# A change to a kernel

A Trainium2 kernel in raw Bass. Each change is traced through the code before it is run; then its result is given, and at the end why.

## The inputs

From the reference program:

~~~python
D_MODEL = 1024
BATCH = 1
SEQ = 256
DEPTH = 4
CHUNK = 64
QBLOCK = 128
ROPE_THETA = 10000.0
NORM_EPS = 1e-6
N_MIXERS = 3
A_HEADS = 8
A_QK_DIM = 64
A_V_DIM = 2 * A_QK_DIM
A_WIDTH = A_HEADS * A_V_DIM
A_QK_WIDTH = A_HEADS * 2 * A_QK_DIM
A_IN = 2 * A_QK_WIDTH + A_WIDTH + A_WIDTH
B_WIDTH = D_MODEL
B_CONV = 31
B_IN = 3 * B_WIDTH
C_HEADS = 8
C_NOPE = 128
C_ROPE = 64
C_QK = C_NOPE + C_ROPE
C_V = 128
C_Q_LORA = 256
C_KV_LORA = 128
C_WIDTH = C_HEADS * C_V
C_IN = C_Q_LORA + C_KV_LORA + C_ROPE + C_WIDTH
N_A = (DEPTH + 2) // 3
N_B = (DEPTH + 1) // 3
N_C = DEPTH // 3
DEPTH_2 = 2
N_EVEN = (DEPTH_2 + 1) // 2
N_ODD = DEPTH_2 // 2
N_Q_HEADS = 8
N_KV_HEADS = 2
HEAD_DIM = 64
Q_GROUP = N_Q_HEADS // N_KV_HEADS
WINDOW = 128
ATTN_BLOCK = 128
ALIBI_MAX = 8.0
CONV_WIDTH_B = D_MODEL // 2
CONV_GROUPS_B = 8
CONV_K_B = 3
Q_DIM = N_Q_HEADS * HEAD_DIM
KV_DIM = N_KV_HEADS * HEAD_DIM
EVEN_IN = Q_DIM + 2 * KV_DIM + 3 * CONV_WIDTH_B
EVEN_MIX = Q_DIM + CONV_WIDTH_B
def setup_inputs(seed=0):
    out = dict(first_inputs(seed))
    for name, value in second_inputs(seed + 1).items():
        if name != "x":
            out[name + "_2"] = value
    return out
def setup_inputs(seed=0):
    import zlib
    import numpy as np
    out = dict(_drawn_inputs(seed))
    spreads = {}
    factors = {'a_norm_g': 3.728,
     'a_q_norm_g': 4.632,
     'a_k_norm_g': 5.767,
     'a_sub_norm_g': 5.764,
     'b_norm_g': 5.924,
     'b_b_in': 8.0,
     'b_conv_b': 8.0,
     'b_ln_g': 8.0,
     'b_ln_b': 8.0,
     'c_norm_g': 5.523,
     'c_cq_norm_g': 8.0,
     'c_ckv_norm_g': 8.0,
     'c_q_norm_g': 8.0,
     'c_k_norm_g': 7.915,
     'norm_mix_2': 3.826,
     'norm_ffn_2': 21.504,
     'hy_q_gain_2': 64.0,
     'hy_k_gain_2': 64.0,
     'hy_sinks_2': 43.152,
     'rg_conv_b_2': 30.162,
     'rg_gate_a_b_2': 64.0,
     'rg_gate_x_b_2': 64.0}
    for name, (base, spread) in spreads.items():
        noise = np.random.default_rng([zlib.crc32(name.encode()), seed]).standard_normal(out[name].shape)
        drawn = base * np.exp(spread * noise) if base else spread * noise
        out[name] = __import__('jax').numpy.asarray(drawn.astype(out[name].dtype))
    for name, factor in factors.items():
        out[name] = (out[name] * factor).astype(out[name].dtype)
    return out
~~~

## The kernel

This version passes the check below. Parts that the changes do not touch are left out, as marked.

~~~python
from contextlib import ExitStack
import numpy as np
import concourse.bass as bass
from concourse import mybir
ALU = mybir.AluOpType
ACT = mybir.ActivationFunctionType
F32 = mybir.dt.float32
F32R = mybir.dt.float32r
I32 = mybir.dt.int32
U32 = mybir.dt.uint32
AX = mybir.AxisListType.X
P = 128
SEQ = 256
TILES = SEQ // P
D = 1024
# ... lines 16 to 18 left out
A_HEADS, A_QK, A_V = 8, 64, 128
# ... lines 20 to 22 left out
C_HEADS, C_NOPE, C_ROPE, C_V = 8, 128, 64, 128
# ... lines 24 to 26 left out
H_HEADS, H_KV_HEADS, H_DIM = 8, 2, 64
# ... lines 28 to 36 left out
N_EXPERTS = 8
# ... lines 38 to 40 left out
ITEMS = 16
# ... lines 42 to 53 left out
N_ROWS = 64
# ... lines 55 to 64 left out
N_SPREAD = SPREAD["a_lam_q1"][0]
def columns(inputs):
    rows = np.zeros((N_ROWS, D), np.float32)
# ... lines 68 to 73 stand in the diff
    half = A_QK // 2
    inverse = (1.0 / (np.float32(10000.0) ** (np.arange(0, A_QK, 2, dtype=np.float32) / np.float32(A_QK)))).astype(np.float32)
    angle = np.arange(SEQ, dtype=np.float32)[:, None] * inverse[None, :]
    cos, sin = np.cos(angle).astype(np.float32), np.sin(angle).astype(np.float32)
# ... lines 78 to 81 left out
    parts = {
# ... lines 83 to 85 left out
        "cos": by_tile(np.concatenate([cos, cos], axis=1)),
        "sin": by_tile(np.concatenate([-sin, sin], axis=1)),
        "back": np.where((back >= 0) & (back < H_WINDOW), back, np.float32(1e33)),
        "before": np.triu(np.ones((P, P), np.float32), 1),
# ... lines 90 to 95 stand in the diff
        at[name] = (col, a.shape[1])
        col += a.shape[1]
    return np.ascontiguousarray(np.concatenate(list(parts.values()), axis=1).astype(np.float32)), at
# ... lines 99 to 102 left out
        self.at = {}
        self.order = {}
# ... lines 105 to 109 left out
        self.at[name] = (ring + n % 4, n // 4)
        self.order[name] = len(self.order)
# ... lines 112 to 114 left out
        bank, use = self.at[before]
        self.at[name] = (bank, use + 1)
class Steps:
    def __init__(self, eng, sem):
        self.eng, self.sem, self.done = eng, sem, 0
    def link(self, instruction):
        self.done = self.done + 1
        instruction.then_inc(self.sem, 1)
        self.eng.wait_ge(self.sem, self.done)
# ... lines 124 to 127 left out
    order = []
    for n, u in enumerate(A_FIRST):
        order += [("product", 2 * u), ("product", 2 * u + 1)]
        before = A_FIRST[n - 1]
# ... lines 132 to 143 left out
    order = []
# ... lines 145 to 158 left out
    kind, u, half, t = piece
# ... lines 160 to 165 left out
    order = []
# ... lines 167 to 214 left out
    order = []
# ... lines 216 to 228 left out
    order = []
# ... lines 230 to 242 left out
    first, last = [("gates", h) for h in range(4)], [("gates", h) for h in range(4, R_HEADS)]
    return [("x", 0), ("x", 1), ("x", 2)] + first + [("x", 3), ("y", 0)] + last + [("y", 1), ("y", 2), ("y", 3)]
def ffn_order():
    order = []
# ... lines 247 to 256 left out
    order = [one for one in order if one not in early]
    at = order.index(("down", FF_STEPS - 2, 1))
    return order[:at] + early + order[at:]
def moe_order():
    last = FF_STEPS - 1
    order = []
    for j in range(FF_STEPS + 1):
        if j < FF_STEPS:
            order += [("gate", j)]
        if 1 <= j <= last:
            order += [("turn", j - 1)]
        if j < FF_STEPS:
# ... lines 269 to 276 stand in the diff
            order += [("down first", last - 1), ("turn", last), ("down second", last - 1)]
        elif j >= 1:
            order += [("down", j - 1)]
    return order
DOWN = {"down": (0, 1), "down first": (0,), "down second": (1,)}
# ... lines 282 to 288 stand in the diff
    def norm(n):
        for i in range(2 if n in RAW_NORMS else 0, 4):
            banks.plan(("norm", n, i), parts=n != 1)
    def a_attention(layer):
        for kind, i in a_attention_order():
# ... lines 294 to 306 left out
        for kind, i in h_order() + h_attention_order():
# ... lines 308 to 328 left out
        for kind, i in c_order() + c_attention_order():
# ... lines 330 to 350 left out
        for kind, i in order:
# ... lines 352 to 356 left out
    for kind, i in b_order():
# ... lines 358 to 370 left out
    for kind, j, t in ffn_order():
# ... lines 372 to 375 left out
    for kind, i in r_order():
# ... lines 377 to 383 left out
    banks.plan("token logits")
    banks.plan("places")
    banks.plan("totals")
# ... lines 387 to 393 stand in the diff
    for i in range(2):
        banks.plan(("moe", "scatter", i), Banks.LONG)
    for i in range(2):
        banks.again(("moe", "scatter", 2 + i), ("moe", "expert", i))
# ... lines 398 to 400 left out
    def __init__(self, src, shape, last, step, plain=False):
        self.src, self.shape, self.last, self.step, self.plain = src, shape, last, step, plain
# ... lines 403 to 406 left out
def plan_granules(w, banks):
    granules, first = [], {}
    halves = 0
    def rows(a, c0, c1, col, n):
# ... lines 411 to 420 left out
        last = (layer, kind, 2 * u + 1) if half == 1 else halves
# ... lines 422 to 425 left out
    def whole(a, col, n, last, plain=False):
# ... lines 427 to 431 left out
        first[layer] = len(granules)
# ... lines 433 to 503 left out
    for before, granule in zip(granules, granules[1:]):
# ... lines 505 to 512 left out
    def rearrange(self, pattern, **sizes):
        return Parts(self.high.rearrange(pattern, **sizes), self.low.rearrange(pattern, **sizes))
class Buffers:
    pass
class Core:
    def __init__(self, nc, ctx, w, consts, const_at, out, banks, plan):
        self.nc, self.w, self.consts, self.out = nc, w, consts, out
        self.banks = banks
# ... lines 521 to 523 left out
        def sb(name, shape, dtype=F32):
            return ctx.enter_context(nc.sbuf_tensor(name, shape, dtype))
        def sem(name):
            return ctx.enter_context(nc.semaphore(name))
# ... lines 528 to 533 left out
        self.hT = Parts(sb("hT_high", [P, KC, SEQ], F32R), sb("hT_low", [P, KC, SEQ], F32R))
        self.yT = Parts(sb("yT_high", [P, KC, SEQ], F32R), sb("yT_low", [P, KC, SEQ], F32R))
        self.const = sb("const", [P, consts.shape[1]])
        self.spread = sb("spread", [P, N_SPREAD])
# ... lines 538 to 545 stand in the diff
        self.best = sb("best", [P, TILES, 8], U32)
        self.carved = 0
        def const(name):
            col, n = const_at[name]
            return self.const[:, col:col + n]
        self.ident, self.before, self.ones, self.mean = const("ident"), const("before"), const("ones"), const("mean")
# ... lines 552 to 557 stand in the diff
        def small(n):
            nonlocal at
            at += n
            return self.small[:, at - n:at]
# ... lines 562 to 566 left out
        self.first_sums, self.second_sums = small(2 * GROUP), small(2)
        self.out_eps = small(2 * GROUP)
        self.decay, self.negdecay = small(KC), small(KC)
        self.soft = [small(KC) for _ in range(6)]
# ... lines 571 to 580 stand in the diff
        self.sink_exp = small(4)
        self.out_ms, self.out_rstd = small(2 * GROUP), small(2 * GROUP)
        self.logits = small(TILES * 8)
        self.sorted = small(TILES * 8)
        self.first = small(TILES * 2)
        self.gap, self.both = small(TILES), small(TILES)
        self.share = small(TILES * 2)
        self.chosen = small(TILES * N_EXPERTS).rearrange("p (t e) -> p t e", t=TILES)
        self.weight = small(TILES * N_EXPERTS).rearrange("p (t e) -> p t e", t=TILES)
        self.place = small(2 * TILES * N_EXPERTS).rearrange("p (s t e) -> p s t e", s=2, t=TILES)
        self.over = small(5 * 8)
        self.one_hot = small(2 * TILES * N_EXPERTS).rearrange("p (t k e) -> p t k e", t=TILES, k=2)
# ... lines 593 to 609 left out
        self.filled = [sem(f"filled_{i}") for i in range(8)]
        self.freed = [sem(f"freed_{i}") for i in range(8)]
        self.own = {e: sem(f"{e}_own") for e in ("act", "dve", "pool")}
# ... lines 613 to 621 left out
        self.gathered = sem("gathered")
# ... lines 623 to 665 left out
        self.r_root_ready = sem("r_root_ready")
        self.r_mixed = sem("r_mixed")
        self.r_gated = sem("r_gated")
# ... lines 669 to 677 stand in the diff
        self.rows_scaled = sem("rows_scaled")
        self.scattered = sem("scattered")
        self.x_back = sem("x_back")
# ... lines 681 to 697 left out
    def bank(self, name):
        return self.psum[:, self.banks.at[name][0], :]
    def take(self, pe, name, more=0):
        b, use = self.banks.at[name]
        if use > 0:
            pe.wait_ge(self.freed[b], use + more)
    def fill(self, matmul, name):
        matmul.then_inc(self.filled[self.banks.at[name][0]], 1)
    def wait_filled(self, eng, name, more=0):
        b, use = self.banks.at[name]
        eng.wait_ge(self.filled[b], use + 1 + more)
    def release(self, instruction, name):
        instruction.then_inc(self.freed[self.banks.at[name][0]], 1)
    def wait_released(self, eng, name, more=0):
        b, use = self.banks.at[name]
        eng.wait_ge(self.freed[b], use + 1 + more)
    def wait_part(self, eng, name, more=0):
# ... lines 715 to 722 left out
    def column(self, name, c, row=0):
# ... lines 724 to 735 left out
def sync_weights(k, sp):
    for t in range(TILES):
        sp.dma_start(k.x[:, t, :], k.w["x"][0].rearrange("(t p) d -> p t d", p=P)[:, t, :]).then_inc(k.x_landed[t], 16)
    sp.dma_start(k.const[:, 0:k.first_const], k.consts[:, 0:k.first_const]).then_inc(k.const_landed, 16)
    for g, granule in enumerate(k.granules):
        if g == 1:
            sp.dma_start(k.const[:, k.first_const:], k.consts[:, k.first_const:]).then_inc(k.rest_landed, 16)
            sp.dma_start(k.spread[:, :], k.w["spread"][:, 0:N_SPREAD].broadcast_to([P, N_SPREAD])).then_inc(k.spread_landed, 16)
# ... lines 744 to 778 left out
def split(k, eng, slot, raw_slot, n, number):
# ... lines 780 to 782 left out
    else:
        eng.wait_ge(k.high_ready, number + 1)
        eng.tensor_tensor(low, raw, high.bitcast(F32), ALU.subtract).then_inc(k.low_ready, 1)
def split_first_piece(k, eng, g):
# ... lines 787 to 789 left out
    for c in range(4):
# ... lines 791 to 793 left out
        else:
# ... lines 795 to 798 left out
            eng.tensor_tensor(low, raw, high.bitcast(F32), ALU.subtract).then_inc(k.first_low if c < 3 else k.low_ready, 1)
# ... lines 800 to 815 left out
        last = pe.matmul(out, lhs[:, c, :], rhs[:, c, :], start=start and c == 0, stop=stop and c == chunks - 1)
# ... lines 817 to 823 left out
def rope_tables(k, v, steps, tables, gain, tile_tables=True):
# ... lines 825 to 831 left out
    steps = k.engine_steps["dve"]
# ... lines 833 to 884 left out
def half_squares(k, act, layer, half):
    for t in range(TILES):
        k.wait_released(act, (layer, "out", 2 * half + t))
        place = 2 * half + t
        last = act.activation(k.h[:, t, 512 * half:512 * (half + 1)], k.x[:, t, 512 * half:512 * (half + 1)], ACT.Square,
                              scale=float(D) ** -0.5, accum_out=k.half_ms[:, place:place + 1])
# ... lines 891 to 906 left out
def first_rows_squares(k, act, layer):
    for i in (0, 2):
        k.wait_released(act, (layer, "out", i))
    act.activation(k.h[:, 0, :], k.x[:, 0, :], ACT.Square, scale=float(D) ** -0.5, accum_out=k.ms[:, 0:1]).then_inc(k.tile_squares, 1)
# ... lines 911 to 918 left out
        if k.banks.order[name] not in k.added:
# ... lines 920 to 926 left out
    at, layer = tiled_at(n), x_from[0][0]
# ... lines 928 to 949 left out
    at, steps = tiled_at(n), k.engine_steps["pool"]
# ... lines 951 to 959 left out
    at = tiled_at(n)
# ... lines 961 to 975 left out
def norm_scalar(k, act, n, x_from):
# ... lines 977 to 984 left out
    if n == 0:
        act.wait_ge(k.x_landed[0], 16)
        act.activation(k.h[:, 0, :], k.x[:, 0, :], ACT.Square, scale=float(D) ** -0.5, accum_out=k.ms[:, 0:1]).then_inc(k.ms_ready, 1)
# ... lines 988 to 1060 left out
        steps = k.engine_steps["pool"]
# ... lines 1062 to 1091 left out
    n, done = k.normed
# ... lines 1093 to 1096 left out
    n, done = k.high_normed
# ... lines 1098 to 1100 left out
def products(k, pe, names, g, lhs, kc, n, first=0, halves=2, ready=None, turn=None):
# ... lines 1102 to 1151 left out
        last = channel_half(k, pe, name, g, half)
# ... lines 1153 to 1163 left out
        last = pe.matmul(out, w.high[:, c, :], k.hT.low[:, c, :], start=False, stop=(c == KC - 1))
# ... lines 1165 to 1190 left out
ATTENTIONS = {"a0": 0, "c": 1, "a1": 2, "h": 3}
WEIGHTED = {"a0": 0, "a1": 1}
SCORE_SCALE = {"c": C_QK ** -0.5, "h": H_DIM ** -0.5}
# ... lines 1194 to 1220 left out
    first = 8 * (2 * (head // 4) + t) + 2 * (head % 4) + m
    return k.q_root[:, first:first + n]
STAGED = {"a0": (8, 0), "c": (12, 12), "a1": (16 + 8, 16), "h": (28, 28)}
GROUP_MS = {"a0": 0, "c": 8, "a1": 26, "h": 34}
Q_EPS = A_QK * EPS
def a_piece(k, pe, layer, piece):
    kind, u, half, t = piece
# ... lines 1228 to 1242 left out
    last = one_pass(pe, k.bank(name), lhs.low, w.high, False, half == 1)
# ... lines 1244 to 1251 left out
    for kind, i in a_order():
# ... lines 1253 to 1267 left out
def a_attention_tensor(k, pe, j, b):
    layer = f"a{j}"
    probs, weights, turned = attention_buffers(k)
    base = ITEMS * ATTENTIONS[layer]
    pe.wait_ge(k.late_keys_ready, 3)
    for step, i in a_attention_order():
# ... lines 1274 to 1294 left out
        if step == "values":
# ... lines 1296 to 1301 left out
            place = A_V * (i % GROUP)
# ... lines 1303 to 1316 left out
    for kind, i in a_order():
        name = (layer, kind, i)
        bank = k.bank(name)
# ... lines 1320 to 1357 left out
def a_attention_scalar(k, act, j, b):
    layer = f"a{j}"
    probs, weights, turned = attention_buffers(k)
    base = ITEMS * ATTENTIONS[layer]
    for s in range(ITEMS + 5):
        for i in A_EVICT.get(s, ()):
            a_evict(k, act, layer, b, i)
        if s < ITEMS:
            t, head = item(s)
            e = keys_of(t)
            act.wait_ge(k.lowest_ready, base + s + 1)
            low = k.lowest.rearrange("p (s m) -> p s m", s=2)[:, s % 2, :]
            name = (layer, "scores", s)
            place = s % (2 * GROUP)
# ... lines 1372 to 1382 left out
        if s >= 6 and (s - 6) % GROUP == 0 and g < 4:
            k.wait_filled(act, (layer, "values", g))
            bank = k.bank((layer, "values", g))
            for h in range(GROUP):
                place = GROUP * (g % 2) + h
# ... lines 1388 to 1393 left out
        if s >= 8 and (s - 8) % GROUP == 0:
# ... lines 1395 to 1397 left out
            act.activation(k.yT.high[:, GROUP * half:GROUP * (half + 1), P * t:P * (t + 1)], src, ACT.Copy,
                           scale=k.column("a_sub_norm_g", 0, j)).then_inc(k.part_ready, 1)
# ... lines 1400 to 1402 left out
def a_attention_vector(k, v, j, b):
    layer = f"a{j}"
    steps = k.engine_steps["dve"]
    probs, weights, turned = attention_buffers(k)
    base = ITEMS * ATTENTIONS[layer]
    for s in range(ITEMS + 5):
# ... lines 1409 to 1418 left out
        if 0 <= i < ITEMS:
            e, slot = keys_of(item(i)[0]), i % 2
            place = i % (2 * GROUP)
# ... lines 1422 to 1430 left out
        if s >= 7 and (s - 7) % GROUP == 0 and g < 4:
# ... lines 1432 to 1439 left out
            for h in range(GROUP):
                place, cols = GROUP * (g % 2) + h, slice(A_V * h, A_V * (h + 1))
# ... lines 1442 to 1449 left out
            v.sem_inc(k.staged, 1)
# ... lines 1451 to 1466 left out
def a_vector(k, v, j):
    b, layer = a_buffers(k, j), f"a{j}"
    steps = k.engine_steps["dve"]
    v.wait_ge(k.tables_ready, TABLES[layer])
    def reduce(i):
# ... lines 1472 to 1474 left out
        v.tensor_reduce(k.group_ms[:, 8 * (i % 4):8 * (i % 4 + 1)], b.squares2[:, i % 2, :].rearrange("p (g d) -> p g d", g=8),
                        AX, ALU.add).then_inc(k.group_ms_ready, 1)
# ... lines 1477 to 1537 left out
    steps = k.engine_steps["pool"]
# ... lines 1539 to 1592 left out
        last = pe.matmul(out, w[:, c, P * half:P * (half + 1)], b.hT[:, c, :], start=(c == 0), stop=(c == KC - 1))
# ... lines 1594 to 1605 left out
    for kind, i in b_order():
# ... lines 1607 to 1627 left out
        last = pe.matmul(k.bank(("b", "sum"))[:, 0:SEQ], k.mean, b.conv[:, c, :], start=(c == 0), stop=(c == KC - 1))
# ... lines 1629 to 1635 left out
        last = pe.matmul(k.bank(("b", "squares"))[:, 0:SEQ], k.mean, b.squares[:, c, :], start=(c == 0), stop=(c == KC - 1))
# ... lines 1637 to 1647 left out
        kind, pair = B_PRODUCTS[i]
# ... lines 1649 to 1692 left out
def b_vector(k, v):
    b = b_buffers(k)
    steps = k.engine_steps["dve"]
# ... lines 1696 to 1719 left out
    def tap_of(c, tap, out, begin):
        window, weight = b.padded[:, c, tap:tap + SEQ], k.column("b_conv_w", c, tap)
# ... lines 1722 to 1830 left out
    kind, u, half, t = piece
# ... lines 1832 to 1849 left out
    last = one_pass(pe, k.bank(name), lhs.low, w.high, False, half == 1)
# ... lines 1851 to 1857 left out
    for kind, i in c_order():
# ... lines 1859 to 1862 left out
        bank = k.bank(name)
# ... lines 1864 to 1893 left out
def c_attention_tensor(k, pe, b):
    for step, i in c_attention_order():
# ... lines 1896 to 1916 left out
        if step == "values":
# ... lines 1918 to 1924 left out
            place = C_V * (i % GROUP)
# ... lines 1926 to 1936 left out
def c_scalar(k, act):
# ... lines 1938 to 1940 left out
    for kind, i in c_order():
        if kind == "piece":
            _, u, half, t = i
# ... lines 1944 to 1951 left out
        bank = k.bank(name)
# ... lines 1953 to 1964 left out
        if kind in ("q", "kv"):
# ... lines 1966 to 1980 left out
            else:
                heads = bank.rearrange("p (h n) -> p h n", h=2)
                act.activation(squares[:, 0:2 * C_NOPE].rearrange("p (h n) -> p h n", h=2), heads[:, :, 0:C_NOPE], ACT.Square,
                               scale=float(C_NOPE) ** -0.5).then_inc(k.c_squares, 1)
# ... lines 1985 to 2004 left out
def c_attention_scalar(k, act, b):
    base = ITEMS * ATTENTIONS["c"]
    for s in range(C_STEPS):
        if s < ITEMS:
            e, name = keys_of(item(s)[0]), ("c", "scores", s)
            act.wait_ge(k.lowest_ready, base + s + 1)
# ... lines 2011 to 2016 left out
            act.sem_inc(k.freed[k.banks.at[name][0]], 1)
# ... lines 2018 to 2031 left out
def c_vector(k, v):
    b = c_buffers(k)
    steps = k.engine_steps["dve"]
# ... lines 2035 to 2038 left out
    base = GROUP_MS["c"]
    turns = [(kind, i) for kind, i in c_order() if kind in ("low", "q", "kv")]
    def roots(n, m):
        first = 8 * ((base + n) % 4)
        return k.group_rstd[:, first:first + m]
    def reduce(n):
        kind, i = turns[n]
# ... lines 2046 to 2048 left out
        last = v.tensor_reduce(k.group_ms[:, col:col + 2], squares[:, 0:2 * C_NOPE].rearrange("p (h n) -> p h n", h=2), AX, ALU.add)
# ... lines 2050 to 2053 left out
    def consume_low(n):
        _, i = turns[n]
        name = ("c", "low", i)
        bank, low, root = k.bank(name), b.low[:, i, :], roots(n, 3)
        v.wait_ge(k.group_rstd_ready, base + n + 1)
# ... lines 2059 to 2064 left out
        v.sem_inc(k.c_low_staged, 1)
    def low_turned(i):
        name = ("c", "lowturn", i)
        bank, tile = k.bank(name), slice(P * i, P * (i + 1))
# ... lines 2069 to 2074 left out
    def consume_q(n):
        _, i = turns[n]
# ... lines 2077 to 2083 left out
        v.wait_ge(k.group_rstd_ready, base + n + 1)
# ... lines 2085 to 2095 left out
    def consume_kv(n):
        _, i = turns[n]
        name, kk, root = ("c", "kv", i), b.k[:, i % 4, :], roots(n, 2)
        k.wait_released(v, name)
        v.wait_ge(k.group_rstd_ready, base + n + 1)
# ... lines 2101 to 2119 left out
def c_attention_vector(k, v, b):
    steps = k.engine_steps["dve"]
    base, scale = ITEMS * ATTENTIONS["c"], SCORE_SCALE["c"]
    for s in range(C_STEPS):
# ... lines 2124 to 2133 left out
        if s >= C_Y_STEP and (s - C_Y_STEP) % GROUP == 0 and g < 4:
            t, half = g // 2, g % 2
            name, place = ("c", "values", g), GROUP * (g % 2)
# ... lines 2137 to 2150 left out
            v.sem_inc(k.staged, 1)
# ... lines 2152 to 2179 left out
    for kind, i in c_order():
        if kind in ("low", "q", "kv"):
# ... lines 2182 to 2212 left out
    last = channel_half(k, pe, name, g, half)
# ... lines 2214 to 2235 left out
    last = one_pass(pe, k.bank(name), lhs.low, w.high, False, half == 0)
# ... lines 2237 to 2240 left out
def h_tensor(k, pe):
    b = h_buffers(k)
    g = k.first_granule["h"]
    for kind, i in h_order():
        name = ("h", kind, i)
        if kind in ("q", "kv"):
# ... lines 2247 to 2260 left out
    for step, i in h_attention_order():
# ... lines 2262 to 2280 left out
        if step == "values":
# ... lines 2282 to 2288 left out
            place, cols = H_DIM * (i % GROUP), slice(H_DIM * (head // 4), H_DIM * (head // 4 + 1))
# ... lines 2290 to 2300 left out
def h_scalar(k, act):
# ... lines 2302 to 2309 left out
    for kind, i in h_order():
# ... lines 2311 to 2315 left out
        bank = k.bank(name)
# ... lines 2317 to 2319 left out
        if kind in ("q", "kv"):
            groups, _ = h_groups(kind)
# ... lines 2322 to 2324 left out
            act.activation(b.squares[:, i, 0:groups * H_DIM], bank[:, 0:groups * H_DIM], ACT.Square,
                           scale=float(H_DIM) ** -0.5).then_inc(k.group_squares, 1)
# ... lines 2327 to 2333 left out
    base = ITEMS * ATTENTIONS["h"]
    for s in range(H_STEPS):
        if s < ITEMS:
            t, head = item(s)
            e = keys_of(t)
            act.wait_ge(k.lowest_ready, base + s + 1)
# ... lines 2340 to 2366 left out
def h_vector(k, v):
    b = h_buffers(k)
    steps = k.engine_steps["dve"]
# ... lines 2370 to 2374 left out
    def reduce(n):
        kind, i = turns[n]
        groups, _ = h_groups(kind)
        ahead(k, v, ("h", kind, i))
        v.wait_ge(k.group_squares, 16 + n + 1)
        v.tensor_reduce(k.group_ms[:, 8 * n:8 * n + groups], b.squares[:, i, 0:groups * H_DIM].rearrange("p (g d) -> p g d", g=groups),
                        AX, ALU.add).then_inc(k.group_ms_ready, 1)
    def consume(n):
        kind, i = turns[n]
        name = ("h", kind, i)
        groups, gain = h_groups(kind)
        bank = k.bank(name)
        v.wait_ge(k.group_rstd_ready, GROUP_MS["h"] + n + 1)
        rstd = over_columns(k.group_rstd[:, 8 * n:8 * n + groups], H_DIM)
        at = P * i if kind == "kv" else 0
# ... lines 2390 to 2392 left out
        if kind == "q":
# ... lines 2394 to 2397 left out
            v.sem_inc(k.h_q_staged, 1)
# ... lines 2399 to 2401 left out
    def convolve(i):
# ... lines 2403 to 2408 left out
        for tap in range(H_TAPS):
            for c in (2 * i, 2 * i + 1):
                window, weight = b.padded[:, c, tap:tap + SEQ], k.column("hy_conv_w_2", c, tap)
# ... lines 2412 to 2415 left out
    def gate(i):
# ... lines 2417 to 2420 left out
        v.sem_inc(k.h_gated, 1)
# ... lines 2422 to 2435 left out
    base, scale = ITEMS * ATTENTIONS["h"], SCORE_SCALE["h"]
    for s in range(H_STEPS):
# ... lines 2438 to 2450 left out
        if s >= H_Y_STEP and (s - H_Y_STEP) % GROUP == 0 and g < 4:
            name, four = ("h", "values", g), slice(GROUP * g, GROUP * (g + 1))
            place = GROUP * (g % 2)
# ... lines 2454 to 2464 left out
            v.sem_inc(k.staged, 1)
# ... lines 2466 to 2499 left out
    b.hidden = k.carve(TILES, FF_STEP)
# ... lines 2501 to 2508 left out
    for kind, j, t in ffn_order():
        name = ("ffn", kind, j, t)
        if kind in ("gate", "up") and t == 0:
# ... lines 2512 to 2557 left out
    for kind, j, t in ffn_order():
# ... lines 2559 to 2573 left out
    for kind, j, t in ffn_order():
# ... lines 2575 to 2603 left out
    for kind, i in r_order():
        name = ("r", kind, i)
        if kind in ("x", "y"):
# ... lines 2607 to 2618 left out
    for at, (half, n) in enumerate(((0, 0), (0, 1), (1, 0), (1, 1))):
# ... lines 2620 to 2694 left out
def r_vector(k, v):
# ... lines 2696 to 2699 left out
    steps = k.engine_steps["dve"]
# ... lines 2701 to 2703 left out
    def conv(pair):
        ahead(k, v, ("r", "x", pair))
        k.wait_released(v, ("r", "x", pair))
        for tap in range(R_TAPS):
            for c in (2 * pair, 2 * pair + 1):
                window, weight = b.padded[:, c, tap:tap + SEQ], k.column("rg_conv_w_2", c, tap)
# ... lines 2710 to 2770 left out
SLOTS = P
CAP = float(SLOTS)
# ... lines 2773 to 2776 left out
    b.placed = k.carve(TILES, SLOTS)
    b.silu = k.carve(2, FF_STEP)
    b.hidden = k.carve(2, FF_STEP)
    b.rows = k.carve(D)
# ... lines 2781 to 2788 left out
def short_turns(t):
    return (MOE_SHORT // 4) * t
# ... lines 2791 to 2800 left out
    at = k.work[0:1, i:i + 1] if isinstance(i, int) else k.work[0:1, bass.ds(i, 1)]
    return eng.value_load(at, min_val=0, max_val=N_EXPERTS - 1)
def round_granules():
    order, granules, halves = moe_order(), [], 0
# ... lines 2805 to 2834 left out
def wait_round_used(k, eng, i, t):
# ... lines 2836 to 2838 left out
    else:
        k.wait_filled(eng, ("moe",) + last, short_turns(t) if last[0] != "expert" else t)
# ... lines 2841 to 2858 left out
def moe_pool(k, pool):
    b = moe_buffers(k)
    rows = k.w["rows"]
    pool.wait_ge(k.h_ready, 2 * (len(NORM_GAIN) - len(UNSCALED) - len(TILED)))
    pool.dma_start(b.gain, k.w["gain"][:, :].broadcast_to([P, D])).then_inc(k.gain_landed, 16)
    base = k.w["base"]
    pool.dma_start(base[0:SEQ, :].rearrange("(t p) d -> p t d", p=P), k.x[:, :, :]).then_inc(k.base_stored, 16)
    pool.dma_start(base[SEQ:SEQ + SLOTS, :], k.x[:, 0, :]).then_inc(k.base_stored, 16)
    pool.wait_ge(k.gain_landed, 16)
    for t in range(TILES):
        pool.tensor_tensor(b.scaled[:, t, :], k.h[:, t, :], b.gain, ALU.mult).then_inc(k.rows_scaled, 1)
    pool.wait_ge(k.rows_scaled, TILES)
# ... lines 2871 to 2882 stand in the diff
def late_expert(t):
    return 2 * t - (N_EXPERTS - 1)
def late_turns(i, t):
    return t - (N_EXPERTS - 1) if i < 2 else late_expert(t)
def moe_wait_scatter(k, sp, i):
    k.wait_released(sp, ("moe", "scatter", i), late_turns(i, k.more + (N_EXPERTS - 1)))
def moe_tensor(k, pe):
# ... lines 2890 to 2916 left out
    pe.wait_ge(k.placed, 2)
# ... lines 2918 to 2920 left out
    with pe.Fori(1, N_EXPERTS - 1) as t:
        moe_round_tensor(k, pe, b, t, True)
    moe_round_tensor(k, pe, b, N_EXPERTS - 1, False)
# ... lines 2924 to 2930 stand in the diff
        for i in range(4):
            scatter_tensor(k, pe, b, i, t)
    more_rounds(k, pe, whole_round)
def scatter_tensor(k, pe, b, i, t):
    half, tile = i // 2, i % 2
    name = ("moe", "scatter", i)
    if i == 0:
        k.wait_released(pe, ("moe", "unplace", 0), short_turns(t))
    k.wait_released(pe, ("moe", "expert", half), late_expert(t))
# ... lines 2940 to 2978 left out
def moe_round_tensor(k, pe, b, t, by_rows):
# ... lines 2980 to 2982 left out
    for kind, i in moe_order():
        name = ("moe", kind, i)
        if kind in ("gate", "up"):
            for half in range(2):
                pe.wait_ge(k.high_ready, round_number(k, i_granule, t) + 1)
                if kind == "gate" and i == 0:
                    if first:
                        k.wait_released(pe, ("moe", "first", half))
                    else:
                        k.wait_released(pe, ("moe", "gather", half), short_turns(t - 1))
# ... lines 2993 to 2999 left out
                if half == 0:
                    last.then_inc(k.half_done, 1)
# ... lines 3002 to 3014 stand in the diff
            k.fill(last, name)
        if kind == "turn":
            k.wait_released(pe, ("moe", "up", i), more)
            k.take(pe, name, more)
# ... lines 3019 to 3030 stand in the diff
            turn_rows(k, pe, b, name, i, more)
        if kind in DOWN:
            k.wait_released(pe, ("moe", "turn", i), more)
            for half in DOWN[kind]:
# ... lines 3035 to 3037 left out
                hidden = b.hiddenT[:, i % 2, 2 * P * half:2 * P * (half + 1)].rearrange("p (c n) -> p c n", c=2)
# ... lines 3039 to 3057 left out
def moe_scalar(k, act):
# ... lines 3059 to 3064 left out
    def one_round(t, by_rows):
# ... lines 3066 to 3081 left out
        if by_rows:
            for i in range(SPLIT):
                split_next(k, act, i, t)
            act.wait_ge(k.rows_known, t + 1)
# ... lines 3086 to 3089 left out
        for half in range(2):
            name = ("moe", "expert", half)
            cols = slice(512 * half, 512 * (half + 1))
            k.wait_filled(act, name, t if by_rows else late_expert(t))
# ... lines 3094 to 3108 left out
def moe_vector(k, v):
# ... lines 3110 to 3113 left out
    k.wait_filled(v, "token logits")
    k.release(v.tensor_copy(k.logits, k.bank("token logits")[:, 0:TILES * 8]), "token logits")
    k.wait_released(v, "token logits")
# ... lines 3117 to 3131 left out
    v.sem_inc(k.routed, 1)
    steps.link(v.tensor_tensor(k.gap, ordered[:, :, 1], ordered[:, :, 0], ALU.subtract))
    v.tensor_tensor(k.gap, k.gap, k.rstd, ALU.mult).then_inc(k.gap_ready, 1)
    k.wait_filled(v, "places")
    bank = k.bank("places")
    places = k.place.rearrange("p s t e -> p s (t e)")
    first_place = v.scalar_tensor_tensor(places[:, 0, :], bank[:, 0:16], 1.0, k.chosen.rearrange("p t e -> p (t e)"), ALU.add, ALU.mult)
    k.release(first_place, "places")
    k.wait_released(v, "places")
    def put(expert, second):
        for tile in range(TILES):
            column = k.place[:, second, tile, expert:expert + 1] if isinstance(expert, int) else \
                k.place[:, second, tile, bass.ds(expert, 1)]
            v.tensor_scalar(b.placed[:, tile, :], k.count, 1.0, column, ALU.add, ALU.is_equal).then_inc(k.placed, 1)
# ... lines 3146 to 3151 left out
    steps.link(v.tensor_scalar(places[:, 1, :], places[:, 0, :], -CAP, None, ALU.add))
    v.wait_ge(k.share_ready, 1)
    share = k.share.rearrange("p (t k) -> p t k", t=TILES)
# ... lines 3155 to 3160 stand in the diff
    listed = k.over[:, 24:24 + N_WORK]
# ... lines 3162 to 3177 stand in the diff
        steps.link(v.tensor_copy(listed[:, 0:1], upto[:, 7:8]))
    def list_work(first, last):
        for r in range(first, last):
            steps.link(v.scalar_tensor_tensor(match, upto, float(r + 1), over, ALU.is_equal, ALU.mult))
# ... lines 3182 to 3184 left out
    def scatter(t, expert, i):
# ... lines 3186 to 3189 left out
        weight = k.weight[:, tile, expert:expert + 1] if isinstance(expert, int) else k.weight[:, tile, bass.ds(expert, 1)]
        k.release(v.scalar_tensor_tensor(part, k.bank(name), weight, part, ALU.mult, ALU.add), name)
    def one_round(t, by_rows):
        more, more_parts = short_turns(t), MOE_PARTS * t
        done = SPLIT
        for index, (kind, i) in enumerate(moe_order()):
# ... lines 3196 to 3204 left out
            if kind == "up" and isinstance(t, int) and t == N_EXPERTS - 1:
                if i == 0:
                    count_work()
# ... lines 3208 to 3229 stand in the diff
                                          ALU.subtract), name)
            if kind == "gather" and by_rows:
                rows_vector(k, v, b, name, i, more, more_parts)
# ... lines 3233 to 3236 left out
        for half in range(2):
            name = ("moe", "expert", half)
            cols = slice(512 * half, 512 * (half + 1))
            v.wait_ge(k.last_high, 2 * (t - (N_EXPERTS - 1)) + half + 1)
# ... lines 3241 to 3259 left out
def build(nc, w, consts, const_at, out, banks, plan, layers=LAYERS):
    with ExitStack() as ctx:
# ... lines 3262 to 3264 left out
        def _(sp):
# ... lines 3266 to 3270 left out
        def _(pe):
# ... lines 3272 to 3278 left out
        def _(v):
# ... lines 3280 to 3289 left out
        def _(act):
# ... lines 3291 to 3300 left out
        def _(pool):
# ... lines 3302 to 3314 left out
def store(k, sp, layers):
    rows = k.out[0].rearrange("(t p) d -> p t d", p=P)
    if layers[-1] == "moe":
        for i in range(4):
# ... lines 3319 to 3321 left out
            sp.dma_start(rows[:, tile, cols], k.x[:, tile, cols]).then_inc(k.stored, 16)
# ... lines 3323 to 3326 left out
    sp.dma_start(rows, k.x[:, :, :]).then_inc(k.stored, 16)
# ... lines 3328 to 3347 left out
def kernel(**inputs):
# ... lines 3349 to 3351 left out
    arrays, w = {}, {}
# ... lines 3353 to 3366 left out
    arrays["in_constants"] = consts
    const_ap = nc.dram_tensor("in_constants", consts.shape, F32, kind="ExternalInput").ap()
# ... lines 3369 to 3374 stand in the diff
    results = run_bass_kernel_spmd(nc, [arrays], core_ids=[0])
    return results.results[0]["out_x"]
~~~

## The check

Each version is built for the chip and then run in the instruction-level simulator with its race detector on. The run must end, and the outputs must be finite and agree with the reference within bounds. A version can fail by a data race, a semaphore race, a deadlock, NaN or inf, wrong values, a read of memory that it has not written, or a refusal by the build. The simulator fills memory that was never written with NaN and refuses most reads of bytes that still belong to an earlier tile. The race detector takes semaphore waits and drains, with what follows from them, as order. Queue order serves between TensorE's matmuls and transposes, except in the row-tile case below; on another engine it does not order a compute instruction's write after an earlier compute instruction's read, whatever the distance. It also counts as data races, when nothing orders them, two engines on one PSUM bank and 32-partition quadrant, reads included; two matmuls from different row tiles of one tiling mode into one bank and quadrant; and two Pool instructions in which different Q7 cores both read or both write the same 16 partitions, the cores being counted from each operand's start partition. A wait on an engine's compute instruction covers its earlier compute instructions. Most reads of SBUF or PSUM bytes last written under another tensor's name are refused, padding included.

## Change 1, to the kernel above

~~~diff
--- before.py
+++ after.py
@@ -68,6 +68,10 @@
     for name, (row, n, width) in VECTOR_ROWS.items():
         rows[row:row + n, 0:width] = np.asarray(inputs[name]).reshape(n, width)
     return rows.reshape(N_ROWS, KC, P).transpose(2, 1, 0).reshape(P, KC * N_ROWS)
+def empty_places():
+    rows = np.zeros((N_EXPERTS, P, 4), np.float32)
+    rows[:, :, 1] = SEQ + np.arange(P, dtype=np.float32)
+    return rows.reshape(N_EXPERTS * P, 4)
 def spread_row(inputs):
     return np.concatenate([np.asarray(inputs[name]).reshape(1, n) for name, (_, n) in SPREAD.items()], axis=1).astype(np.float32)
 def constants(inputs):
@@ -90,6 +94,7 @@
         "ones": np.ones((P, P), np.float32),
         "mean": np.full((P, P), 1.0 / D, np.float32),
         "count": np.broadcast_to(np.arange(P, dtype=np.float32), (P, P)),
+        "spare_place": (P * (N_EXPERTS + np.arange(2 * TILES, dtype=np.float32))[None, :] + q + 1.0),
     }
     at, col = {}, 0
     for name, a in parts.items():
@@ -269,8 +274,6 @@
             order += [("up", j)]
         if j == 1:
             order += [("unplace", 0)]
-        if j == 2:
-            order += [("index", 0)]
         if j == FF_STEPS:
             order += [("gather", 0), ("gather", 1)]
         if j == last:
@@ -282,7 +285,7 @@
 RAW_NORM = {"b": 2, "c": 3, "h": 5, "r": 7}
 RAW_NORMS = tuple(RAW_NORM.values())
 UNSCALED = (0, 2, 3, 5)
-MOE_SHORT = sum(kind != "index" and kind not in DOWN for kind, _ in moe_order())
+MOE_SHORT = sum(kind not in DOWN for kind, _ in moe_order())
 assert MOE_SHORT % 4 == 0
 def plan_banks():
     banks = Banks()
@@ -387,7 +390,7 @@
     for i in range(2):
         banks.plan(("moe", "first", i), parts=True)
     for kind, j in moe_order():
-        if kind != "index" and kind not in DOWN:
+        if kind not in DOWN:
             banks.plan(("moe", kind, j), parts=kind in ("gather", "turn"))
     for half in range(2):
         banks.plan(("moe", "expert", half), Banks.LONG)
@@ -538,8 +541,8 @@
         self.arena = sb("arena", [P, ARENA])
         self.small = sb("small", [P, 704])
         self.work = sb("work", [P, 16], I32)
-        self.index = sb("index", [P, 1], mybir.dt.uint32)
-        self.row_index = sb("row_index", [P, 1], mybir.dt.uint32)
+        self.place_row = sb("place_row", [P, 2 * TILES], mybir.dt.uint32)
+        self.rows_of = sb("rows_of", [P, N_EXPERTS, 2], mybir.dt.uint32)
         self.router = sb("router", [P, KC, N_EXPERTS])
         self.router_parts = Parts(sb("router_high", [P, KC, N_EXPERTS], F32R), sb("router_low", [P, KC, N_EXPERTS], F32R))
         self.late_keys = sb("late_keys", [P, 2 * P], F32R)
@@ -552,6 +555,7 @@
         self.cos = const("cos").rearrange("p (t d) -> p t d", t=TILES)
         self.sin = const("sin").rearrange("p (t d) -> p t d", t=TILES)
         self.back, self.count, self.neghalf = const("back"), const("count"), const("neghalf")
+        self.spare_place = const("spare_place")
         self.vecs = const("vecs").rearrange("p (c r) -> p c r", c=KC)
         self.first_const = const_at["cos"][0]
         at = 0
@@ -571,10 +575,11 @@
         self.group_ms, self.group_rstd = small(4 * 8), small(4 * 8)
         self.top, self.lowest, self.sums, self.inverse = small(4), small(4), small(4), small(4)
         self.ratio = small(2)
-        self.token = small(3 * TILES).rearrange("p (t c) -> p t c", t=TILES)
-        self.spare_row, self.minus_spare_row = small(3), small(1)
-        self.found = small(3)
-        self.row_weight = self.found[:, 1:2]
+        self.entry = small(2 * TILES * 4).rearrange("p (t k c) -> p t k c", t=TILES, k=2)
+        self.taken = small(N_EXPERTS * 4).rearrange("p (e c) -> p e c", e=N_EXPERTS)
+        self.row_weight = small(1)
+        self.taken_place = small(2 * TILES * N_EXPERTS).rearrange("p (t k e) -> p t k e", t=TILES, k=2)
+        self.place_of, self.beyond, self.to_spare = small(2 * TILES), small(2 * TILES), small(2 * TILES)
         self.b_eps = small(1)
         self.c_sums = small(ITEMS)
         self.h_sums, self.h_sink_exps, self.h_neg_sinks = small(ITEMS), small(ITEMS), small(H_HEADS)
@@ -669,9 +674,11 @@
         self.r_high_ready = sem("r_high_ready")
         self.routed = sem("routed")
         self.placed = sem("placed")
-        self.tokens_ready = sem("tokens_ready")
-        self.pairs_filled = sem("pairs_filled")
-        self.found_ready = sem("found_ready")
+        self.entries_ready = sem("entries_ready")
+        self.places_cleared = sem("places_cleared")
+        self.places_written = sem("places_written")
+        self.places_back = sem("places_back")
+        self.rows_of_ready = sem("rows_of_ready")
         self.rows_known = sem("rows_known")
         self.base_stored = sem("base_stored")
         self.gain_landed = sem("gain_landed")
@@ -2871,12 +2878,25 @@
     pool.dma_start(rows.rearrange("(t p) d -> p t d", p=P), b.scaled).then_inc(k.rows_stored, 16)
     pool.wait_ge(k.rows_stored, 16)
     pool.wait_ge(k.base_stored, 32)
+    places = k.w["places"]
+    pool.dma_start(places[0:N_EXPERTS * P, :], k.w["empty_places"]).then_inc(k.places_cleared, 16)
+    pool.wait_ge(k.places_cleared, 16)
+    pool.wait_ge(k.entries_ready, 2)
+    for t in range(TILES):
+        for choice in range(2):
+            place = k.place_row[:, 2 * t + choice:2 * t + choice + 1]
+            pool.indirect_dma_start(places, bass.IndirectOffsetOnAxis(ap=place, axis=0), k.entry[:, t, choice, :], None)\
+                .then_inc(k.places_written, 16)
+    pool.wait_ge(k.places_written, 16 * 2 * TILES)
+    pool.dma_start(k.taken, places[0:N_EXPERTS * P, :].rearrange("(e p) c -> p e c", p=P)).then_inc(k.places_back, 16)
+    pool.wait_ge(k.rows_of_ready, 1)
     for t in range(N_EXPERTS - 1):
-        k.wait_released(pool, ("moe", "unplace", 0), short_turns(t))
-        pool.indirect_dma_start(b.rows, None, rows, bass.IndirectOffsetOnAxis(ap=k.index[:, 0:1], axis=0)).then_inc(k.gathered, 16)
+        if t >= 1:
+            k.wait_released(pool, ("moe", "gather", 1), short_turns(t - 1))
+        pool.indirect_dma_start(b.rows, None, rows, bass.IndirectOffsetOnAxis(ap=k.rows_of[:, t + 1, 0:1], axis=0)).then_inc(k.gathered, 16)
         for half in range(2):
             k.wait_released(pool, ("moe", "expert", half), t)
-        pool.indirect_dma_start(base, bass.IndirectOffsetOnAxis(ap=k.row_index[:, 0:1], axis=0), k.x[:, 0, :], None,
+        pool.indirect_dma_start(base, bass.IndirectOffsetOnAxis(ap=k.rows_of[:, t, 1:2], axis=0), k.x[:, 0, :], None,
                                 compute_op=ALU.add).then_inc(k.scattered, 16)
     pool.wait_ge(k.scattered, 16 * (N_EXPERTS - 1))
     pool.dma_start(k.x[:, :, :], base[0:SEQ, :].rearrange("(t p) d -> p t d", p=P)).then_inc(k.x_back, 16)
@@ -2924,7 +2944,7 @@
     for i in range(4):
         scatter_tensor(k, pe, b, i, N_EXPERTS - 1)
     def whole_round(t, _):
-        pe.wait_ge(k.placed, 2 * t + 2)
+        pe.wait_ge(k.placed, 2 * t - 2 * (N_EXPERTS - 3))
         for i in range(2):
             gather_tensor(k, pe, b, ("moe", "gather", i), i, short_turns(t - 1))
         moe_round_tensor(k, pe, b, t, False)
@@ -3002,13 +3022,12 @@
                 i_granule += 1
             k.fill(last, name)
         if kind == "unplace" and by_rows:
-            pe.wait_ge(k.tokens_ready, t + 1)
             k.take(pe, name, more)
-            out = k.bank(name)[:, 2 * P:2 * P + 3]
-            for tile in range(TILES):
-                pe.matmul(out, b.placed[:, tile, :], k.token[:, tile, :], start=(tile == 0), stop=False)
-            pe.matmul(out, k.ident, k.spare_row, start=False, stop=True).then_inc(k.pairs_filled, 1)
+            pe.sem_inc(k.filled[k.banks.at[name][0]], 1)
+            pe.sem_inc(k.freed[k.banks.at[name][0]], 1)
         if kind == "unplace" and not by_rows:
+            if isinstance(t, int):
+                pe.wait_ge(k.placed, 4)
             k.take(pe, name, more)
             for tile in range(TILES):
                 last = pe.transpose(k.bank(name)[:, P * tile:P * (tile + 1)], b.placed[:, tile, :], k.ident)
@@ -3019,12 +3038,6 @@
             for c in range(4):
                 last = pe.transpose(k.bank(name)[:, P * c:P * (c + 1)], b.hidden[:, i % 2, P * c:P * (c + 1)], k.ident)
             k.fill(last, name)
-        if kind == "index" and by_rows:
-            pe.wait_ge(k.placed, 2 * t + 4)
-            out = k.bank(("moe", "unplace", 0))[:, 2 * P + 4:2 * P + 5]
-            for tile in range(TILES):
-                last = pe.matmul(out, b.placed[:, tile, :], k.token[:, tile, 0:1], start=(tile == 0), stop=(tile == TILES - 1))
-            k.fill(last, ("moe", "unplace", 0))
         if kind == "gather" and by_rows:
             if i == 0:
                 pe.wait_ge(k.gathered, 16 * t + 16)
@@ -3155,6 +3168,7 @@
     steps.link(v.tensor_scalar(share[:, :, 0], k.both, 1.0, None, ALU.add))
     steps.link(v.reciprocal(share[:, :, 0], share[:, :, 0]))
     steps.link(v.tensor_tensor(share[:, :, 1], share[:, :, 0], k.both, ALU.mult))
+    steps.link(v.tensor_tensor(k.taken_place, k.one_hot, k.place[:, 0, :, :].unsqueeze(2).broadcast_to([P, TILES, 2, N_EXPERTS]), ALU.mult))
     steps.link(v.tensor_tensor(hot, hot, over_columns(k.share, 8), ALU.mult))
     steps.link(v.tensor_tensor(k.weight, k.one_hot[:, :, 0, :], k.one_hot[:, :, 1, :], ALU.add))
     over, upto, match = k.over[:, 0:8], k.over[:, 8:16], k.over[:, 16:24]
@@ -3162,16 +3176,22 @@
     k.wait_filled(v, "totals")
     k.release(v.tensor_scalar(over, k.bank("totals")[:, 0:8], CAP, None, ALU.is_gt), "totals")
     k.wait_released(v, "totals")
-    v.memset(k.token, 1.0)
-    steps.link(v.memset(k.spare_row, 0.0))
-    steps.link(v.tensor_tensor_reduce(b.hidden[:, 1, 0:P], k.ident, k.count, 1.0, 0.0, ALU.mult, ALU.add, k.token[:, 0, 0:1]))
-    v.tensor_scalar(k.token[:, 1, 0:1], k.token[:, 0, 0:1], float(P), None, ALU.add)
-    v.tensor_scalar(k.spare_row[:, 0:1], k.token[:, 0, 0:1], float(SEQ), None, ALU.add)
-    steps.link(v.tensor_scalar(k.minus_spare_row, k.token[:, 0, 0:1], -1.0, -float(SEQ), ALU.mult, ALU.add))
-    def weigh(expert):
-        column = k.weight[:, :, expert:expert + 1] if isinstance(expert, int) else k.weight[:, :, bass.ds(expert, 1)]
-        v.tensor_copy(k.token[:, :, 1:2], column).then_inc(k.tokens_ready, 1)
-    weigh(0)
+    steps.link(v.tensor_reduce(k.place_of, k.taken_place.rearrange("p t k e -> p (t k) e"), AX, ALU.add))
+    steps.link(v.tensor_scalar(k.beyond, k.place_of, CAP, None, ALU.is_gt))
+    steps.link(v.scalar_tensor_tensor(k.place_of, k.first, float(P), k.place_of, ALU.mult, ALU.add))
+    steps.link(v.tensor_tensor(k.to_spare, k.spare_place, k.place_of, ALU.subtract))
+    steps.link(v.tensor_tensor(k.to_spare, k.to_spare, k.beyond, ALU.mult))
+    steps.link(v.tensor_tensor(k.place_of, k.place_of, k.to_spare, ALU.add))
+    v.tensor_scalar(k.place_row[:, :], k.place_of, -1.0, None, ALU.add).then_inc(k.entries_ready, 1)
+    own = b.hidden[:, 1, 0:P]
+    steps.link(v.tensor_tensor_reduce(own, k.ident, k.count, 1.0, 0.0, ALU.mult, ALU.add, k.entry[:, 0, 0, 0:1]))
+    v.tensor_copy(k.entry[:, :, :, 2], share).then_inc(steps.sem, 1)
+    v.tensor_scalar(k.entry[:, 1, 0, 0:1], k.entry[:, 0, 0, 0:1], float(P), None, ALU.add).then_inc(steps.sem, 1)
+    steps.done += 2
+    v.wait_ge(steps.sem, steps.done)
+    steps.link(v.tensor_copy(k.entry[:, :, 0, 1:2], k.entry[:, :, 0, 0:1]))
+    v.tensor_copy(k.entry[:, :, 1, 0:2], k.entry[:, :, 0, 0:2]).then_inc(k.entries_ready, 1)
+    put(N_EXPERTS - 1, 0)
     def count_work():
         steps.link(v.memset(listed[:, N_WORK - 1:N_WORK], 0.0))
         steps.link(v.tensor_tensor_scan(upto, k.ones[:, 0:8], over, 0.0, ALU.mult, ALU.add))
@@ -3208,22 +3228,16 @@
                 elif i <= 4:
                     list_work(2 * i - 2, 2 * i)
             if kind == "unplace" and by_rows:
-                v.wait_ge(k.pairs_filled, t + 1)
-                if not isinstance(t, int):
+                if isinstance(t, int):
+                    v.wait_ge(k.places_back, 16)
+                    v.tensor_copy(k.rows_of[:, :, :], k.taken[:, :, 0:2]).then_inc(k.rows_of_ready, 1)
+                else:
                     v.wait_ge(k.scattered, 16 * t)
-                v.tensor_copy(k.found, k.bank(name)[:, 2 * P:2 * P + 3]).then_inc(k.found_ready, 1)
-                v.wait_ge(k.found_ready, t + 1)
-                v.scalar_tensor_tensor(k.row_index[:, 0:1], k.found[:, 2:3], k.minus_spare_row, k.found[:, 0:1],
-                                       ALU.mult, ALU.add).then_inc(k.rows_known, 1)
-                put(t + 1, 0)
-                weigh(t + 1)
+                weight = k.taken[:, t, 2:3] if isinstance(t, int) else k.taken[:, bass.ds(t, 1), 2:3].rearrange("p e c -> p (e c)")
+                v.tensor_copy(k.row_weight, weight).then_inc(k.rows_known, 1)
             if kind == "unplace" and not by_rows:
                 k.wait_filled(v, name, more)
                 k.release(v.tensor_copy(b.unplaced, k.bank(name)[:, 0:TILES * P].rearrange("p (t q) -> p t q", t=TILES)), name)
-            if kind == "index" and by_rows:
-                name = ("moe", "unplace", 0)
-                k.wait_filled(v, name, more)
-                k.release(v.tensor_copy(k.index[:, 0:1], k.bank(name)[:, 2 * P + 4:2 * P + 5]), name)
             if kind == "turn":
                 k.wait_part(v, name, more_parts)
                 k.release(v.tensor_tensor(b.hiddenT.low[:, i % 2, :], k.bank(name), b.hiddenT.high[:, i % 2, :].bitcast(F32),
@@ -3369,6 +3383,9 @@
     arrays["in_gain"] = np.ascontiguousarray(inputs["norm_ffn_2"][1:2])
     w["gain"] = nc.dram_tensor("in_gain", (1, D), F32, kind="ExternalInput").ap()
     w["base"] = nc.dram_tensor("base", (SEQ + SLOTS, D), F32, kind="Internal").ap()
+    arrays["in_empty_places"] = empty_places()
+    w["empty_places"] = nc.dram_tensor("in_empty_places", (N_EXPERTS * P, 4), F32, kind="ExternalInput").ap()
+    w["places"] = nc.dram_tensor("places", ((N_EXPERTS + 2 * TILES) * P, 4), F32, kind="Internal").ap()
     w["rows"] = nc.dram_tensor("rows", (SEQ, D), F32, kind="Internal").ap()
     out = nc.dram_tensor("out_x", (1, SEQ, D), F32, kind="ExternalOutput").ap()
     build(nc, w, const_ap, const_at, out, banks, plan)
~~~

### Trace

1. The diff, in order.
   - `empty_places()` makes a [1024, 4] table: 0, 256+p, 0, 0. The constant `spare_place` is added.
   - The `index` entries leave `moe_order`, `MOE_SHORT` and the bank plan.
   - SBUF: `place_row` [P,4] and `rows_of` [P,8,2] replace `index` and `row_index`.
   - `small`: `entry` (16), `taken` (32), `row_weight` (1), `taken_place` (32) and three of 4 replace 13 columns.
   - Semaphores: `entries_ready`, `places_cleared`, `places_written`, `places_back`, `rows_of_ready`.
   - Pool clears DRAM `places`, scatters four times into it, reads it back, and then gathers through `rows_of`.
   - TensorE: `unplace` by rows becomes two `sem_inc`; the `placed` counts change; the index matmuls go.
   - VectorE: computes places and entries, calls `put(N_EXPERTS - 1, 0)`, and copies `taken` to `rows_of` and `row_weight`.
   - `in_empty_places` and `places` [1536, 4] are declared in DRAM.

2. Does `MOE_SHORT` move? The old sum already excluded `index`, and the old plan skipped it. The count and ring positions stay.

3. Does `small` overflow 704? It grows by 93 − 13 = 80 columns. The printed `small(...)` calls come to about 514 with the new ones. Five further lines are left out, leaving room for about 190. Nothing printed shows an overflow. The other SBUF growth is under 100 bytes per partition.

4. Are the place numbers in range? `places[:, 0, :]` holds one-based places. `taken_place` takes the product before `hot` is scaled, and the link orders the later write. Expert 3, place 5 gives 384 + 5 − 1 = 388. Expert 7, place 128 gives 1023. Place 129 sets `beyond`, so the result is `spare_place` − 1 = 128·(8+j)+q, at most 128·11+127 = 1535. The table has 1536 rows. Each token and choice owns its own row, so the Trainium skill's warning on repeated scatter indices is met. The definition of `q` is left out.

5. Are VectorE's results ready for Pool? `place_row` gives the first `entries_ready` increment and the last `entry` copy the second; Pool waits for 2. The two unlinked entry writes add 2 to `steps.done` and are waited on together. The two later copies read linked or waited data. This closes.

6. Which bytes of `entry` are written? Column 0: `k.entry[:, 0, 0, 0:1]` by the reduce, `k.entry[:, 1, 0, 0:1]` by adding P. Column 1: `k.entry[:, :, 0, 1:2]` by a copy. For choice 1, `k.entry[:, :, 1, 0:2]` gets columns 0 and 1. Column 2: `v.tensor_copy(k.entry[:, :, :, 2], share)`. No printed line writes column 3 for any tile or choice.

7. Who reads column 3? Pool's source is `k.entry[:, t, choice, :]`, four floats, in all four scatters. For t=0, choice=0 that includes the unwritten fourth float on every partition. Indices do not skip it, and the spare path also sends the whole row. The table clear writes column 3 in DRAM only, not in `entry`. A memset of the whole `small` tensor in lines left out would close it, but none is printed. Later compute takes only `k.taken[:, :, 0:2]` and column 2, so the number never enters arithmetic; the read itself still takes place.

8. Do the four scatters race? They share `places_written`, and Pool waits for the full 64, which is the complete sum of all four. The Trainium skill's warning about a shared semaphore concerns intermediate counts, and none is used. The rows are disjoint by step 4. The clear is awaited at 16 before them. Whether the detector resolves the dynamic addresses is not shown.

9. Does `put(7, 0)` overwrite `b.placed` while TensorE reads it for `first`? TensorE waits for `placed` 2 and then runs the first gathers. The VectorE lines 3146 to 3151, before the put, are left out; they are where its part of `first` could be taken. The earlier wait on `totals` precedes that gather on TensorE and would not cover it alone. The deciding lines are hidden, so nothing is established.

10. `placed` counts: `put(0)` gives 2 and `put(7)` gives 4. Round 7 waits for 4. `whole_round` at t=8 waits 16 − 10 = 6, and at t=9 waits 8. Each further round adds 2. This agrees.

11. Does the empty `unplace` turn break a bank? `k.take` waits for the earlier uses to be freed, and then TensorE adds one to filled and freed. The Trainium skill says a sequencer increment is no completion signal, but no work belongs to this turn. The previous use's completion is already implied by its release. The next release on that bank needs a later fill from TensorE. Counts stay ordered.

12. Pool rounds. t=0 gathers expert 1 after `rows_of_ready`. For t=1, `gather 1` of round 0 must be released, so TensorE has finished with `b.rows`. t=6 gathers expert 7 and raises `gathered` to 112, which TensorE's round 6 awaits as 16·6+16. Scatter t waits for both expert halves, and `rows_of` is not rewritten. No cycle appears.

13. `row_weight` in round 3 is rewritten after `scattered` reaches 48, so round 2's expert eviction is over. In round 0 VectorE waits for `places_back` 16, and Pool needs the earlier `entries_ready` to get there. `rows_known` becomes 1, as ScalarE expects.

14. Weighing: semaphores, counts and addresses hold as printed. The one fault met on every schedule is the DMA read of the fourth column of `entry`, which no printed line writes and which comes before any possible damage later on. Its doubt lies in a hidden memset of `small`, or in a simulator that lets a copy of unwritten bytes through. The forecast is a refusal for reading unwritten memory at the first scatter into `places`, with moderate confidence.

Verdict before the run: it reads memory that it has not written, or goes out of bounds (chance of passing: 45 in 100).

### Result

The version read memory that it had not written, or went out of bounds.

~~~text
RuntimeError: Attempt to read data for sbuf tensor small (id: 18) accessed memory that's partially uninitialized
~~~

## Trying a fix

Steps 6 and 7 found it. The message's tensor `small` holds `entry`, and the source `k.entry[:, t, choice, :]` takes four floats per partition where VectorE writes columns 0, 1 and 2. A linked memset of `entry` supplies column 3; `taken` needs none, since `empty_places` fills four columns.

~~~diff
--- before.py
+++ after.py
@@ -3184,4 +3184,5 @@
     steps.link(v.tensor_tensor(k.place_of, k.place_of, k.to_spare, ALU.add))
     v.tensor_scalar(k.place_row[:, :], k.place_of, -1.0, None, ALU.add).then_inc(k.entries_ready, 1)
+    steps.link(v.memset(k.entry, 0.0))
     own = b.hidden[:, 1, 0:P]
     steps.link(v.tensor_tensor_reduce(own, k.ident, k.count, 1.0, 0.0, ALU.mult, ALU.add, k.entry[:, 0, 0, 0:1]))
~~~

The memset writes all 16 columns of `entry`, and its link orders it before the real values. The last copy, which raises `entries_ready` to 2, comes later, so Pool's wait covers the zeros. `link` keeps its own count, and no space is added. The risk lies in what the first fault hid: `put(N_EXPERTS - 1, 0)` against the first gathers' reads of `b.placed`, and the dynamic scatter itself. A pass is more likely than not. Chance of passing: 69 in 100.

The patched version passed the check.

The run confirms that zeroing `entry` ends the refusal, and no second fault showed; the patched version was not run on a chip. The memset gives column 3 a real writer, so it cures the fault and gives up no part of the change. Its link adds one VectorE wait. Zeroing only `k.entry[:, :, :, 3:4]` before the second `entries_ready` increment would be another place to mend; it was not run.

## Why change 1 failed

The rule, that a DMA's read of never-written SBUF bytes is refused even where the value is unused, comes from the check. Before the change, `v.memset(k.token, 1.0)` filled every column of the old record before single columns were overwritten; the change dropped it. By the code a chip would copy a stray fourth float into `places` and back into `taken`, while VectorE uses only `k.taken[:, :, 0:2]` and column 2.

The trace in hindsight. The forecast was right, and steps 6 and 7 decided it. Recounted: `small` grows by 93 − 13 = 80, the largest spare row is 11·128 + 127 = 1535, and `whole_round` waits for 6 at t=8 and 8 at t=9. The result settles the doubt in step 7: no left-out memset covers these bytes. Steps 3, 4 and 9 rested partly on left-out lines, and step 8 left open how dynamic addresses are treated. The patched version has the same code at those places and met no refusal there in the simulator.

To carry over. When a change builds padded records field by field and a DMA sends whole records, count the columns written against the columns the DMA reads, including padding that no later instruction uses.
